# A change to a kernel

A Trainium2 kernel in Tile. Each change is traced through the code before it is run; then its result is given, and at the end why.

## The inputs

From the reference program:

~~~python
D_MODEL = 1024
BATCH = 1
SEQ = 512
DEPTH = 2
MEM_LEN = 256
GRID_W = 64
CHUNK = 128
Q_BLOCK = 128
EPS = 1e-6
GM_GROUPS = 4
GM_GROUP_DIM = 128
GM_WIDTH = GM_GROUPS * GM_GROUP_DIM
HEAD_DIM = 64
N_Q_HEADS = 8
N_KV_HEADS = 2
Q_PER_KV = N_Q_HEADS // N_KV_HEADS
ATT_WIDTH = N_Q_HEADS * HEAD_DIM
KV_WIDTH = N_KV_HEADS * HEAD_DIM
ROPE_THETA = 10000.0
MIX_WIDTH = GM_WIDTH + ATT_WIDTH
IN_WIDTH = 2 * GM_WIDTH + ATT_WIDTH + 2 * KV_WIDTH
SPLITS = (GM_WIDTH, 2 * GM_WIDTH, 2 * GM_WIDTH + ATT_WIDTH, 2 * GM_WIDTH + ATT_WIDTH + KV_WIDTH)
X_HEADS = 4
X_HEAD_DIM = D_MODEL // X_HEADS
N_EXPERTS = 16
EC_FACTOR = 2
EXPERT_FF = 1024
kernel_name = 'hybrid_gmlp_gqa_ec_encoder'
_drawn_inputs = setup_inputs
def setup_inputs(seed: int = 0) -> dict:
    key = jax.random.key(seed)
    ks = jax.random.split(key, 24)
    def nrm(k, shape, scale):
        return jax.random.normal(k, shape, jnp.float32) * scale
    def gain(k, shape):
        return 1.0 + 0.05 * jax.random.normal(k, shape, jnp.float32)
    L, D = DEPTH, D_MODEL
    return {
        'x': nrm(ks[0], (BATCH, SEQ, D), 1.0),
        'mem': nrm(ks[1], (BATCH, MEM_LEN, D), 1.0),
        'mix_norm_g': gain(ks[2], (L, D)),
        'w_in': nrm(ks[3], (L, D, IN_WIDTH), D ** -0.5),
        'gm_v_norm_g': gain(ks[4], (L, GM_WIDTH)),
        'gm_w_s': nrm(ks[5], (L, GM_GROUPS, CHUNK, CHUNK), CHUNK ** -0.5),
        'gm_b_s': gain(ks[6], (L, GM_GROUPS, CHUNK)),
        'q_norm_g': gain(ks[7], (L, HEAD_DIM)),
        'k_norm_g': gain(ks[8], (L, HEAD_DIM)),
        'branch_norm_g': gain(ks[9], (L, 2, GM_WIDTH)),
        'w_out': nrm(ks[10], (L, MIX_WIDTH, D), MIX_WIDTH ** -0.5),
        'xattn_norm_g': gain(ks[11], (L, D)),
        'mem_norm_g': gain(ks[12], (D,)),
        'xattn_w_q': nrm(ks[13], (L, D, D), D ** -0.5),
        'xattn_w_kv': nrm(ks[14], (L, D, 2 * D), D ** -0.5),
        'xattn_w_o': nrm(ks[15], (L, D, D), D ** -0.5),
        'ffn_norm_g': gain(ks[16], (L, D)),
        'w_router': nrm(ks[17], (L, D, N_EXPERTS), D ** -0.5),
        'w_gate': nrm(ks[18], (L, N_EXPERTS, D, EXPERT_FF), D ** -0.5),
        'w_up': nrm(ks[19], (L, N_EXPERTS, D, EXPERT_FF), D ** -0.5),
        'w_down': nrm(ks[20], (L, N_EXPERTS, EXPERT_FF, D), EXPERT_FF ** -0.5),
        'final_norm_g': gain(ks[21], (D,)),
    }
def setup_inputs(seed=0):
    import zlib
    import numpy as np
    out = dict(_drawn_inputs(seed))
    spreads = {}
    factors = {'xattn_norm_g': 5.971, 'mem_norm_g': 5.861, 'ffn_norm_g': 2.703}
    for name, (base, spread) in spreads.items():
        noise = np.random.default_rng([zlib.crc32(name.encode()), seed]).standard_normal(out[name].shape)
        drawn = base * np.exp(spread * noise) if base else spread * noise
        out[name] = jnp.asarray(drawn.astype(out[name].dtype))
    for name, factor in factors.items():
        out[name] = (out[name] * factor).astype(out[name].dtype)
    return out
~~~

## The kernel

This version passes the check below.

~~~python
import math
from contextlib import ExitStack
import numpy as np
import concourse.bass as bass
import concourse.mybir as mybir
F32 = mybir.dt.float32
F32R = mybir.dt.float32r
U32 = mybir.dt.uint32
I32 = mybir.dt.int32
BF16 = mybir.dt.bfloat16
AF = mybir.ActivationFunctionType
ALU = mybir.AluOpType
AX = mybir.AxisListType
PSUM = bass.MemoryType.PSUM
P = 128
D = 1024
S = 512
L = 2
M = 256
TT = S // P
KD = D // P
NE = 16
CAP = 64
FF = 1024
NH = 8
EPS = 1e-6
def build(tc, a, out):
    nc = tc.nc
    es = ExitStack()
    ent = es.enter_context
    def pool(stack, name, bufs=1, **kw):
        return stack.enter_context(tc.tile_pool(name=name, bufs=bufs, reuse_waits="tile", **kw))
    base = pool(es, "base")
    wk = pool(es, "wk", 2)
    RD, RM = 3, (11, 15)
    ring = [None]
    ps = ent(tc.tile_pool(name="ps", bufs=4, space=PSUM))
    def bank(tag):
        return ps.tile([P, 512], F32, name=tag, tag=tag, bufs=4)
    def slot(shape, dt, nm):
        return ring[0].tile(shape, dt, name=nm, tag="w")
    def load(src, b, c):
        t = slot([P, b, c], F32, "w")
        nc.sync.dma_start(t, src)
        return t
    def split_ps(p, hi, lo, col=None):
        if col is None:
            nc.scalar.activation(hi, p, AF.Copy)
            nc.vector.tensor_tensor(lo, p, hi.bitcast(F32), op=ALU.subtract)
        else:
            nc.scalar.activation(hi, p, AF.Copy, scale=col)
            nc.vector.scalar_tensor_tensor(lo, p, col, hi.bitcast(F32), op0=ALU.mult, op1=ALU.subtract)
    def mm3(o, lh, ll, rh, rl, start, stop):
        nc.tensor.matmul(o, lh, rh, start=start, stop=False)
        nc.tensor.matmul(o, lh, rl, start=False, stop=False)
        nc.tensor.matmul(o, ll, rh, start=False, stop=stop)
    def sumsq(dst, src, n):
        j = wk.tile([P, 1024], BF16, name="junk", tag="junk", bufs=1)
        nc.scalar.activation(j[:, 0:n], src, AF.Square, accum_out=dst)
    def rstd_from(dst, ssq, n):
        sh = list(ssq.shape)
        w = 1
        for d in sh[1:]:
            w *= d
        v = wk.tile(sh, F32, name="nv", tag=f"nv{w}")
        t = wk.tile(sh, F32, name="nt", tag=f"nt{w}")
        vec = nc.vector
        vec.tensor_scalar(v, ssq, 1.0 / n, EPS, op0=ALU.mult, op1=ALU.add)
        y = dst.bitcast(I32)
        vec.tensor_scalar(y, v.bitcast(I32), 1, None, op0=ALU.arith_shift_right)
        vec.tensor_scalar(y, y, -1, 0x5F3759DF, op0=ALU.mult, op1=ALU.add)
        vec.tensor_scalar(v, v, -0.5, None, op0=ALU.mult)
        for _ in range(3):
            vec.tensor_tensor(t, dst, dst, op=ALU.mult)
            vec.tensor_tensor(t, t, v, op=ALU.mult)
            vec.scalar_tensor_tensor(dst, t, 1.5, dst, op0=ALU.add, op1=ALU.mult)
    def x_stats():
        return (wk.tile([P, TT], F32, name="ssq_x", tag="ssq_x"), wk.tile([P, TT], F32, name="r_x", tag="r_x"))
    def tsl(t):
        return slice(t * P, (t + 1) * P)
    def nosync(after, before, why):
        tc.add_manual_dep(after.ins, before.ins.name,
                          mybir.DependencyInfo(mybir.DependencyClass.NoSync, mybir.DependencyReason.DATA), reason=why)
    x = base.tile([P, TT, D], F32, name="x")
    xin = a["x"].rearrange("(t p) d -> p t d", p=P)
    for t in range(TT):
        nc.sync.dma_start(x[:, t], xin[:, t])
    ident = base.tile([P, P], F32, name="ident")
    nc.scalar.dma_start(ident, a["cst"][:, 0:P])
    cols = base.tile([P, 80], F32, name="cols")
    nc.scalar.dma_start(cols, a["cols"])
    wrt = base.tile([P, L, KD, NE], F32, name="wrt")
    nc.scalar.dma_start(wrt, a["wrt"])
    ones = base.tile([P, 1], F32, name="ones")
    nc.vector.memset(ones, 1.0)
    C_MIX, C_XAT, C_FFN, C_BR, C_MEM, C_BS = 0, 16, 32, 48, 64, 72
    def col(base_, l, k):
        return cols[:, base_ + l * 8 + k:base_ + l * 8 + k + 1]
    nc.gpsimd.tensor_tensor(wrt, wrt, cols[:, C_FFN:C_FFN + 16].rearrange("p (l k) -> p l k", l=L)[:, :, :, None]
                            .broadcast_to([P, L, KD, NE]), op=ALU.mult)
    def x_transposed(hs, t):
        for half in range(2):
            p = bank("m")
            for kk in range(4):
                k = half * 4 + kk
                nc.tensor.transpose(p[:, tsl(kk)], x[:, t, tsl(k)], ident)
            p3 = p.rearrange("p (k s) -> p k s", k=4)
            split_ps(p3, hs[half][0][:, :, tsl(t)], hs[half][1][:, :, tsl(t)])
    def aT_tiles(aTp):
        return [(aTp.tile([P, 4, S], F32R, name="ah", tag="aT"), aTp.tile([P, 4, S], F32R, name="al", tag="aT"))
                for _ in range(2)]
    def stream(wp, src, c0, width, gain=None):
        kp = 2048 // width
        n = 512 // width
        v = src.rearrange("(k p) c -> p k c", p=P)
        nk = v.shape[1]
        for k0 in range(0, nk, kp):
            wt = load(v[:, k0:k0 + kp, c0:c0 + width], kp, width)
            yield from split_w(wp, wt, k0, gain)
    def split_sb(src, hi, lo, eng):
        nc.scalar.activation(hi, src, AF.Copy)
        eng.tensor_tensor(lo, src, hi.bitcast(F32), op=ALU.subtract)
    def split_w(wp, wt, k0, gain=None, eng=None):
        kp, width = wt.shape[1], wt.shape[2]
        n = 512 // width
        for s0 in range(0, kp, n):
            hi = wp.tile([P, n, width], F32R, name="wh", tag="wh")
            lo = wp.tile([P, n, width], F32R, name="wl", tag="wl")
            for i in range(n):
                if eng is not None:
                    split_sb(wt[:, s0 + i], hi[:, i], lo[:, i], eng)
                else:
                    split_ps(wt[:, s0 + i], hi[:, i], lo[:, i],
                             None if gain is None else col(gain[0], gain[1], k0 + s0 + i))
            yield [(k0 + s0 + i, hi[:, i], lo[:, i]) for i in range(n)]
    def tok_group(wp, tag, aT, src, c0, width, evac, gain=None, post=None):
        banks = [bank(tag) for _ in range(TT)]
        nk = src.shape[0] // P
        def mm(part, t):
            for k, wh, wl in part:
                h, lo = aT[k // 4]
                mm3(banks[t][:, 0:width], h[:, k % 4, tsl(t)], lo[:, k % 4, tsl(t)], wh, wl, k == 0, k == nk - 1)
        held = []
        for part in stream(wp, src, c0, width, gain):
            if post is not None and part[-1][0] >= nk - 2 * len(part):
                held += part
                if part[-1][0] < nk - 1:
                    continue
                part = held
                for t in range(TT + 1):
                    if t < TT:
                        mm(part, t)
                        evac(t, banks[t][:, 0:width])
                    if t > 0:
                        post(t - 1)
                return
            for one in part:
                for t in range(TT):
                    mm([one], t)
        for t in range(TT):
            evac(t, banks[t][:, 0:width])
    kvs = ExitStack()
    KV = None
    mem_src = a["mem"].rearrange("(t p) d -> p t d", p=P)
    def kv_tiles():
        return KV.tile([P, KD, M], F32, name="KT"), KV.tile([P, 2, D], F32, name="V")
    rm = base.tile([P, 2], F32, name="rm")
    def mem_transposed(mem, mTh, mTl, tmp=None):
        if tmp is None:
            ssm = wk.tile([P, 2], F32, name="ssm")
            for t in range(2):
                sumsq(ssm[:, t:t + 1], mem[:, t], D)
            rstd_from(rm, ssm, D)
        for t in range(2):
            nc.gpsimd.tensor_scalar(mem[:, t], mem[:, t], rm[:, t:t + 1], None, op0=ALU.mult)
        for k2 in range(KD // 2):
            p = bank("m")
            for i in range(2):
                for t in range(2):
                    nc.tensor.transpose(p[:, tsl(i * 2 + t)], mem[:, t, tsl(2 * k2 + i)], ident)
            for i in range(2):
                k = 2 * k2 + i
                ps_ = p[:, i * M:(i + 1) * M]
                if tmp is None:
                    split_ps(ps_, mTh[:, k], mTl[:, k], col(C_MEM, 0, k))
                else:
                    raw = tmp.tile([P, M], F32, name="mraw")
                    nc.scalar.activation(raw, ps_, AF.Copy, scale=col(C_MEM, 0, k))
                    split_sb(raw, mTh[:, k], mTl[:, k], nc.gpsimd)
    def kv_stream(wp, l, q):
        return stream(wp, a["xattn_w_kv"][l], q * 512, 512)
    def k_group(wp, n, mTs, KT, parts):
        ac = [bank("acc") for _ in range(4)]
        for part in parts:
            for k, wh, wl in part:
                for c in range(4):
                    mm3(ac[c][:, 0:M], wh[:, tsl(c)], wl[:, tsl(c)], mTs[0][:, k], mTs[1][:, k], k == 0, k == KD - 1)
        for c in range(4):
            nc.scalar.copy(KT[:, n * 4 + c], ac[c][:, 0:M])
    def v_group(wp, n, mTs, V, parts):
        ac = [bank("acc") for _ in range(2)]
        for part in parts:
            for k, wh, wl in part:
                for c in range(2):
                    mm3(ac[c], mTs[0][:, k, tsl(c)], mTs[1][:, k, tsl(c)], wh, wl, k == 0, k == KD - 1)
        for c in range(2):
            nc.scalar.copy(V[:, c, n * 512:(n + 1) * 512], ac[c])
    for l in range(L):
        dense = ExitStack()
        wp = pool(dense, f"wp{l}", 3)
        aTp = pool(dense, f"aT{l}", 4)
        s2 = ExitStack()
        if l == 0:
            KV = pool(kvs, "kv", side="right")
        ring[0] = pool(s2, f"ringd{l}", RD, side="right")
        atp = pool(s2, f"atp{l}", 2)
        s1 = ExitStack()
        at = pool(s1, f"at{l}")
        hT = aT_tiles(aTp)
        ssq, rx = x_stats()
        for t in range(TT):
            sumsq(ssq[:, t:t + 1], x[:, t], D)
            x_transposed(hT, t)
        rstd_from(rx, ssq, D)
        rows = at.tile([P, 768], F32, name="rows")
        nc.sync.dma_start(rows, a["rows"][:, l])
        wsT = at.tile([P, 4, P], F32, name="wsT")
        nc.sync.dma_start(wsT, a["wsT"][:, l * 4:(l + 1) * 4])
        rp = at.tile([P, 2, 2, TT, 64], F32, name="rp")
        for i in range(2):
            nc.sync.dma_start(rp[:, i], a["rope"])
        for i in range(2):
            for j in range(2):
                o0 = 512 + (2 * i + j) * 64
                nc.gpsimd.tensor_tensor(rp[:, i, j], rp[:, i, j],
                                        rows[:, None, o0:o0 + 64].broadcast_to([P, TT, 64]), op=ALU.mult)
        w_in = a["w_in"][l]
        gmix = (C_MIX, l)
        qd = at.tile([P, TT, 8, 2, 64], F32, name="qd", tag="qd")
        kd = at.tile([P, TT, 2, 2, 64], F32, name="kd")
        vv = at.tile([P, TT, P], F32, name="vv")
        sq = wk.tile([P, TT, 10], F32, name="sq")
        def qk_in(src, dst, nh, ssq, r):
            s3 = src.rearrange("p (h d) -> p h d", h=nh)
            j = at.tile([P, 8, 64], F32, name="rj", tag="rj", bufs=2)[:, 0:nh]
            nc.scalar.activation(j, s3, AF.Square, scale=r)
            nc.vector.tensor_scalar(dst[:, :, 0], s3, r, None, op0=ALU.mult)
            nc.vector.tensor_reduce(ssq, j, axis=AX.X, op=ALU.add)
        def rope(dst, nh, i, t):
            t1 = at.tile([P, 8, 64], F32, name="rt", tag="rj", bufs=2)[:, 0:nh]
            s = dst[:, :, 0]
            s4 = s.rearrange("p h (i two) -> p h i two", two=2)
            t4 = t1.rearrange("p h (i two) -> p h i two", two=2)
            st4 = rp[:, i, 1, t].rearrange("p (i two) -> p i two", two=2)
            for o in range(2):
                nc.gpsimd.tensor_tensor(t4[:, :, :, o], s4[:, :, :, 1 - o],
                                        st4[:, None, :, o].broadcast_to([P, nh, 32]), op=ALU.mult)
            nc.vector.tensor_tensor(s, s, rp[:, i, 0, t][:, None, :].broadcast_to([P, nh, 64]), op=ALU.mult)
            nc.gpsimd.tensor_tensor(dst[:, :, 1], s, t1, op=ALU.add)
            nc.vector.tensor_tensor(s, s, t1, op=ALU.add)
        def kv_evac(t, b):
            qk_in(b[:, 0:P], kd[:, t], 2, sq[:, t, 8:10], rx[:, t:t + 1])
            nc.scalar.activation(vv[:, t], b[:, P:M], AF.Copy, scale=rx[:, t:t + 1])
        tok_group(wp, "m", hT, w_in, 1536, 256, kv_evac, gmix)
        rk = wk.tile([P, TT, 2], F32, name="rk")
        rstd_from(rk, sq[:, :, 8:10], 64)
        for t in range(TT):
            nc.vector.tensor_tensor(kd[:, t, :, 0], kd[:, t, :, 0],
                                    rk[:, t][:, :, None].broadcast_to([P, 2, 64]), op=ALU.mult)
            rope(kd[:, t], 2, 1, t)
        ks = []
        for h in range(2):
            p = bank("m")
            for t in range(TT):
                nc.tensor.transpose(p[:, tsl(t)], kd[:, t, h].rearrange("p two d -> p (two d)"), ident)
            kh = at.tile([P, S], F32R, name="kh", bufs=2)
            kl = at.tile([P, S], F32R, name="kl", bufs=2)
            split_ps(p, kh, kl)
            ks.append((kh, kl))
        tok_group(wp, "acc", hT, w_in, 1024, 512,
                  lambda t, b: qk_in(b, qd[:, t], 8, sq[:, t, 0:8], rx[:, t:t + 1]), gmix,
                  post=lambda t: rope(qd[:, t], 8, 0, t))
        qsc = wk.tile([P, TT, 8], F32, name="qsc")
        rstd_from(qsc, sq[:, :, 0:8], 64)
        nqsc = wk.tile([P, TT, 8], F32, name="nqsc")
        nc.vector.tensor_scalar(nqsc, qsc, -0.125, None, op0=ALU.mult)
        nc.vector.tensor_scalar(qsc, qsc, 0.125, None, op0=ALU.mult)
        ath = atp.tile([P, 4, S], F32R, name="ath", tag="a2")
        atl = atp.tile([P, 4, S], F32R, name="atl", tag="a2")
        sqs = at.tile([P, S], F32, name="sqs")
        last_exp = [None]
        def q_stack(h):
            p = bank("m")
            for t in range(TT):
                nc.tensor.transpose(p[:, tsl(t)], qd[:, t, h].rearrange("p two d -> p (two d)"), ident)
            qs = at.tile([P, S], F32R, name="qs", bufs=2)
            nc.scalar.activation(qs, p, AF.Copy)
            nc.vector.tensor_tensor(qs[64:128], p[64:128], qs[64:128].bitcast(F32), op=ALU.subtract)
            return qs
        def probs(h, qs, t):
            kh, kl = ks[h // 4]
            s = bank("m")
            nc.tensor.matmul(s, qs[:, tsl(t)], kh, start=True, stop=False)
            nc.tensor.matmul(s, qs[:, tsl(t)], kl, start=False, stop=True)
            m = wk.tile([P, 1], F32, name="m", bufs=4)
            nc.vector.tensor_reduce(m, s, axis=AX.X, op=ALU.max)
            nb = wk.tile([P, 1], F32, name="nb", bufs=4)
            nc.vector.tensor_tensor(nb, m, nqsc[:, t, h:h + 1], op=ALU.mult)
            pt = at.tile([P, S], F32, name="P", bufs=7)
            rs = wk.tile([P, 1], F32, name="rs", bufs=4)
            last_exp[0] = nc.scalar.activation(pt, s, AF.Exp, bias=nb, scale=qsc[:, t, h:h + 1], accum_out=rs)
            ri = wk.tile([P, 1], F32, name="ri", bufs=4)
            nc.vector.reciprocal(ri, rs)
            nc.vector.tensor_scalar(pt, pt, ri, None, op0=ALU.mult)
            return pt
        def p_transposed(Ps, kt):
            p = bank("m")
            for t in range(TT):
                nc.tensor.transpose(p[:, tsl(t)], Ps[t][:, tsl(kt)], ident)
            o = at.tile([P, S], F32, name="PT", bufs=5)
            nc.scalar.copy(o, p)
            return o
        def pv_pair(hp, PTs):
            pv = bank("m")
            kvh = hp // 2
            for kt in range(TT):
                for i in range(2):
                    nc.tensor.matmul(pv[i * 64:(i + 1) * 64], vv[:, kt, kvh * 64:(kvh + 1) * 64], PTs[i][kt],
                                     start=kt == 0, stop=kt == TT - 1)
            if hp == 0:
                nc.scalar.activation(sqs, pv, AF.Square)
            else:
                sqt = at.tile([P, S], F32, name="sqt")
                nc.scalar.activation(sqt, pv, AF.Square)
                nc.gpsimd.tensor_tensor(sqs, sqs, sqt, op=ALU.add)
            split_ps(pv, ath[:, hp], atl[:, hp], col(C_BR, l, 4 + hp))
        prev, PTs = None, []
        for h in range(NH + 1):
            cur, PT = [], []
            qs = q_stack(h) if h < NH else None
            for t in range(TT):
                if h < NH:
                    cur.append(probs(h, qs, t))
                if h > 0:
                    PT.append(p_transposed(prev, t))
            if h > 0:
                PTs.append(PT)
                if h % 2 == 0:
                    pv_pair(h // 2 - 1, PTs[-2:])
            prev = cur
        last_exp = last_exp[0]
        v = at.tile([P, TT, S], F32, name="v")
        u = at.tile([P, TT, S], F32, name="u", tag="qd")
        ssv = wk.tile([P, TT], F32, name="ssv")
        tok_group(wp, "acc", hT, w_in, 512, 512,
                  lambda t, b: nc.vector.tensor_scalar(v[:, t], b, rx[:, t:t + 1], None, op0=ALU.mult), gmix)
        def gelu(dst, src, **kw):
            g = nc.scalar.activation(dst, src, AF.Gelu_apprx_tanh, **kw)
            nosync(g, last_exp, "one table switch")
        for t in range(TT):
            gelu(v[:, t], v[:, t])
            sumsq(ssv[:, t:t + 1], v[:, t], 512)
        tok_group(wp, "acc", hT, w_in, 0, 512, lambda t, b: gelu(u[:, t], b, scale=rx[:, t:t + 1]), gmix)
        rv = wk.tile([P, TT], F32, name="rv")
        rstd_from(rv, ssv, 512)
        for t in range(TT):
            nc.vector.scalar_tensor_tensor(v[:, t], v[:, t], rv[:, t:t + 1], rows[:, 0:512],
                                           op0=ALU.mult, op1=ALU.mult)
        r_at = wk.tile([P, TT], F32, name="r_at")
        pss = bank("m")
        for t in range(TT):
            nc.tensor.matmul(pss[:, t:t + 1], sqs[:, tsl(t)], ones, start=True, stop=True)
        rstd_from(r_at, pss[:, 0:TT], 512)
        def out_proj(tag, pair, r0, n, r, post=None):
            def evac(t, b):
                xs_ = x[:, t, n * 512:(n + 1) * 512]
                nc.vector.scalar_tensor_tensor(xs_, b, r[:, t:t + 1], xs_, op0=ALU.mult, op1=ALU.add)
            tok_group(wp, tag, [pair], a["w_out"][l][r0:r0 + 512], n * 512, 512, evac, post=post)
        ssg = wk.tile([P, TT], F32, name="ssg")
        r_gm = wk.tile([P, TT], F32, name="r_gm")
        gmh = aTp.tile([P, 4, S], F32R, name="gmh", tag="aT")
        gml = aTp.tile([P, 4, S], F32R, name="gml", tag="aT")
        for g in range(4):
            mx = bank("m")
            gs = tsl(g)
            nc.tensor.matmul(mx, wsT[:, g], v[:, :, gs], start=True, stop=True)
            nc.vector.scalar_tensor_tensor(u[:, :, gs], mx.rearrange("p (t c) -> p t c", t=TT),
                                           cols[:, C_BS + l * 4 + g:C_BS + l * 4 + g + 1], u[:, :, gs],
                                           op0=ALU.add, op1=ALU.mult)
        for g in range(4):
            p = bank("m")
            for t in range(TT):
                nc.tensor.transpose(p[:, tsl(t)], u[:, t, tsl(g)], ident)
            split_ps(p, gmh[:, g], gml[:, g], col(C_BR, l, g))
        for t in range(TT):
            sumsq(ssg[:, t:t + 1], u[:, t], 512)
        rstd_from(r_gm, ssg, 512)
        s1.close()
        out_proj("acc", (ath, atl), 512, 0, r_at)
        out_proj("acc", (ath, atl), 512, 1, r_at)
        if l == 0:
            mTs = [atp.tile([P, KD, M], F32R, name="mT", tag="a2") for _ in range(2)]
            mem_transposed(load(mem_src, 2, D), *mTs)
            KT, V = kv_tiles()
        out_proj("acc", (gmh, gml), 0, 0, r_gm)
        s3 = ExitStack()
        xb = pool(s3, f"xb{l}")
        hT = [(aTp.tile([P, 4, S], F32R, name="ah", tag="aT"), aTp.tile([P, 4, S], F32R, name="al", tag="aT")),
              (xb.tile([P, 4, S], F32R, name="ah1"), xb.tile([P, 4, S], F32R, name="al1"))]
        ssq, rx = x_stats()
        def x1_done(t):
            x_transposed(hT, t)
            sumsq(ssq[:, t:t + 1], x[:, t], D)
        out_proj("acc", (gmh, gml), 0, 1, r_gm, post=x1_done)
        rstd_from(rx, ssq, D)
        xsc = wk.tile([P, TT], F32, name="xsc")
        nc.vector.tensor_scalar(xsc, rx, 1.0 / 16.0, None, op0=ALU.mult)
        nxsc = wk.tile([P, TT], F32, name="nxsc")
        nc.vector.tensor_scalar(nxsc, rx, -1.0 / 16.0, None, op0=ALU.mult)
        if l == 0:
            for n in range(2):
                k_group(wp, n, mTs, KT, kv_stream(wp, 0, n))
        qh = xb.tile([P, KD, S], F32R, name="qh")
        ql = xb.tile([P, KD, S], F32R, name="ql")
        def q_group(n):
            ac = [bank("acc") for _ in range(4)]
            for part in stream(wp, a["xattn_w_q"][l], n * 512, 512, (C_XAT, l)):
                for k, wh, wl in part:
                    h, lo = hT[k // 4]
                    for c in range(4):
                        mm3(ac[c], wh[:, tsl(c)], wl[:, tsl(c)], h[:, k % 4], lo[:, k % 4], k == 0, k == KD - 1)
            for c in range(4):
                split_ps(ac[c], qh[:, n * 4 + c], ql[:, n * 4 + c])
        def scores(hp):
            Ps = []
            kk = []
            for i in range(2):
                h = 2 * hp + i
                hi = xb.tile([P, 2, M], F32R, name="kh", bufs=2)
                lo = xb.tile([P, 2, M], F32R, name="kl", bufs=2)
                split_ps(KT[:, 2 * h:2 * h + 2], hi, lo)
                kk.append((hi, lo))
            for t in range(TT):
                s = bank("m")
                for i in range(2):
                    h = 2 * hp + i
                    for c in range(2):
                        mm3(s[:, i * M:(i + 1) * M], qh[:, 2 * h + c, tsl(t)], ql[:, 2 * h + c, tsl(t)],
                            kk[i][0][:, c], kk[i][1][:, c], c == 0, c == 1)
                m = wk.tile([P, 2], F32, name="m2", bufs=4)
                nc.vector.tensor_reduce(m, s.rearrange("p (i m) -> p i m", i=2), axis=AX.X, op=ALU.max)
                nb = wk.tile([P, 2], F32, name="nb2", bufs=4)
                nc.vector.tensor_scalar(nb, m, nxsc[:, t:t + 1], None, op0=ALU.mult)
                pt = xb.tile([P, 2, M], F32, name="P", bufs=8)
                rs = wk.tile([P, 2], F32, name="rs2", bufs=4)
                for i in range(2):
                    nc.scalar.activation(pt[:, i], s[:, i * M:(i + 1) * M], AF.Exp, bias=nb[:, i:i + 1],
                                         scale=xsc[:, t:t + 1], accum_out=rs[:, i:i + 1])
                ri = wk.tile([P, 2], F32, name="ri2", bufs=4)
                nc.vector.reciprocal(ri, rs)
                for i in range(2):
                    nc.vector.tensor_scalar(pt[:, i], pt[:, i], ri[:, i:i + 1], None, op0=ALU.mult)
                Ps.append(pt)
            return Ps
        q_group(0)
        P0 = scores(0)
        q_group(1)
        P1 = scores(1)
        if l == 0:
            for n in range(2):
                v_group(wp, n, mTs, V, kv_stream(wp, 0, 2 + n))
        oT = []
        for hp, Ps in ((0, P0), (1, P1)):
            oh = aTp.tile([P, 4, S], F32R, name="oh", tag="aT")
            ol = aTp.tile([P, 4, S], F32R, name="ol", tag="aT")
            for i in range(2):
                h = 2 * hp + i
                Vh = xb.tile([P, 2, M], F32R, name="Vh", bufs=1)
                Vl = xb.tile([P, 2, M], F32R, name="Vl", bufs=1)
                split_ps(V[:, :, h * M:(h + 1) * M], Vh, Vl)
                PT = []
                for mt in range(2):
                    p = bank("m")
                    for t in range(TT):
                        nc.tensor.transpose(p[:, tsl(t)], Ps[t][:, i, tsl(mt)], ident)
                    ph = xb.tile([P, S], F32R, name="PTh", bufs=2)
                    pl = xb.tile([P, S], F32R, name="PTl", bufs=2)
                    split_ps(p, ph, pl)
                    PT.append((ph, pl))
                for c in range(2):
                    o = bank("acc")
                    for mt in range(2):
                        mm3(o, Vh[:, mt, tsl(c)], Vl[:, mt, tsl(c)], PT[mt][0], PT[mt][1], mt == 0, mt == 1)
                    split_ps(o, oh[:, 2 * i + c], ol[:, 2 * i + c])
            oT.append((oh, ol))
        s3.close()
        s2.close()
        if l == L - 1:
            kvs.close()
        rst = ExitStack()
        ring[0] = pool(rst, f"ringm{l}", RM[l], side="right")
        def o_evac(n):
            def f(t, b):
                xs_ = x[:, t, n * 512:(n + 1) * 512]
                nc.vector.tensor_tensor(xs_, b, xs_, op=ALU.add)
            return f
        tok_group(wp, "acc", oT, a["xattn_w_o"][l], 0, 512, o_evac(0))
        ssq, rx = x_stats()
        plg = bank("m")
        xt2 = pool(dense, f"x2t{l}")
        pos = (0, 2, 1, 3)
        def x2_done(t):
            x2t = xt2.tile([P, KD, P], F32, name="x2t")
            for half in range(2):
                p = bank("m")
                for kk in range(4):
                    nc.tensor.transpose(p[:, tsl(kk)], x[:, t, tsl(half * 4 + kk)], ident)
                cp = nc.scalar.copy if half == 0 else nc.vector.tensor_copy
                cp(x2t[:, half * 4:half * 4 + 4], p.rearrange("p (k s) -> p k s", k=4))
            j = pos[t]
            sumsq(ssq[:, j:j + 1], x[:, t], D)
            for k in range(KD):
                nc.tensor.matmul(plg[:, j * NE:(j + 1) * NE], x2t[:, k], wrt[:, l, k], start=k == 0, stop=k == KD - 1)
        tok_group(wp, "acc", oT, a["xattn_w_o"][l], 512, 512, o_evac(1), post=x2_done)
        dense.close()
        mo = ExitStack()
        kv_next = l + 1 < L
        if kv_next:
            wp2 = pool(mo, "wp_kv", 3)
            mem = load(mem_src, 2, D)
            mTs = [slot([P, KD, M], F32R, "mT") for _ in range(2)]
            wkv = a["xattn_w_kv"][l + 1].rearrange("(k p) c -> p k c", p=P)
            kvw = [[(k0, load(wkv[:, k0:k0 + 4, n * 512:(n + 1) * 512], 4, 512)) for k0 in (0, 4)] for n in range(3)]
        mp = pool(mo, f"mo{l}")
        iota = mp.tile([P, 513], F32, name="iota")
        nc.scalar.dma_start(iota, a["cst"][:, P:P + 513])
        gx = mp.tile([P, 8], F32, name="gx")
        ix = mp.tile([P, 8], F32, name="ix")
        rstd_from(rx, ssq, D)
        lg = mp.tile([P, TT, NE], F32, name="lg")
        sm = wk.tile([P, TT], F32, name="sm")
        def bc(v):
            return v[:, :, None].broadcast_to([P, TT, NE])
        nc.vector.tensor_tensor(lg, plg[:, 0:TT * NE].rearrange("p (t e) -> p t e", t=TT), bc(rx), op=ALU.mult)
        nc.vector.tensor_reduce(sm, lg, axis=AX.X, op=ALU.max)
        nc.vector.tensor_tensor(lg, lg, bc(sm), op=ALU.subtract)
        nc.scalar.activation(lg, lg, AF.Exp)
        nc.vector.tensor_reduce(sm, lg, axis=AX.X, op=ALU.add)
        nc.vector.reciprocal(sm, sm)
        nc.vector.tensor_tensor(lg, lg, bc(sm), op=ALU.mult)
        H = S // 2
        affT = mp.tile([2 * NE, H], F32, name="affT")
        pT = bank("m")
        for b in range(2):
            nc.tensor.transpose(pT[0:2 * NE, tsl(b)], lg[:, 2 * b:2 * b + 2].rearrange("p a e -> p (a e)"), ident)
        nc.vector.tensor_copy(affT, pT[0:2 * NE, 0:H])
        vals = mp.tile([2 * NE, CAP], F32, name="vals")
        idx = mp.tile([2 * NE, CAP], U32, name="idx")
        for r in range(CAP // 8):
            rs_ = slice(r * 8, (r + 1) * 8)
            nc.vector.max(vals[:, rs_], affT)
            nc.vector.max_index(idx[:, rs_], vals[:, rs_], affT)
            if r + 1 < CAP // 8:
                nc.vector.match_replace(affT, vals[:, rs_], affT, -1.0)
        vi = mp.tile([2 * NE, 2, 2, 2, CAP], F32, name="vi")
        for e in range(2):
            for rev in range(2):
                st = -1 if rev else 1
                nc.vector.tensor_copy(vi[:, 0, rev, e], vals[:, ::st])
                nc.vector.tensor_scalar(vi[:, 1, rev, e], idx[:, ::st], iota[0:2 * NE, 512:513], None, op0=ALU.add)
        pt = bank("m")
        for i in range(2):
            for rev in range(2):
                o0 = (2 * i + rev) * 2 * NE
                nc.tensor.transpose(pt[:, o0:o0 + 2 * NE], vi[:, i, rev].rearrange("p two s -> p (two s)"),
                                    ident[0:2 * NE, 0:2 * NE])
        ms = mp.tile([P, 4, 2, 8, 2], F32, name="ms")
        nc.vector.tensor_copy(ms, pt[:, 0:P].rearrange("p (f a j e) -> p f a j e", f=4, a=2, j=8))
        mk = mp.tile([P, 8, 2], F32, name="mk")
        va, vb, ia, ib = ms[:, 0, 0], ms[:, 1, 1], ms[:, 2, 0], ms[:, 3, 1]
        nc.vector.tensor_tensor(mk, va, vb, op=ALU.is_ge)
        nc.vector.tensor_tensor(ia, ia, ib, op=ALU.subtract)
        nc.vector.tensor_tensor(ia, ia, mk, op=ALU.mult)
        for e in range(2):
            sl = slice(e * 64, (e + 1) * 64)
            nc.vector.tensor_tensor(ix[sl], ia[sl, :, e], ib[sl, :, e], op=ALU.add)
        for e in range(2):
            sl = slice(e * 64, (e + 1) * 64)
            nc.vector.tensor_tensor(gx[sl], va[sl, :, e], vb[sl, :, e], op=ALU.max)
        wg_, wu_, wd_ = a["w_gate"][l], a["w_up"][l], a["w_down"][l]
        def wload(src, e, k0):
            return load(src[e].rearrange("(k p) c -> p k c", p=P)[:, k0:k0 + 2], 2, D)
        def one_hot(pr):
            o = mp.tile([P, S], F32R, name="oS", bufs=2)
            nc.vector.tensor_scalar(o, iota[:, 0:512], ix[:, pr:pr + 1], None, op0=ALU.is_equal)
            return o
        rsl = mp.tile([P, 8], F32, name="rsl")
        def gather(prs, src):
            n = len(prs)
            oG = mp.tile([P, TT, n, P], F32R, name="oG", tag="oG")
            xT = mp.tile([P, KD, n, P], F32, name="xT", tag="xT")
            p1 = bank("m")
            for i, pr in enumerate(prs):
                o = one_hot(pr)
                p = bank("m")
                for t in range(TT):
                    nc.tensor.transpose(p[:, tsl(t)], o[:, tsl(t)].bitcast(F32), ident)
                nc.scalar.copy(oG[:, :, i], p.rearrange("p (t s) -> p t s", t=TT))
            for i, pr in enumerate(prs):
                for t in range(TT):
                    j = pos[t]
                    nc.tensor.matmul(p1[:, i:i + 1], oG[:, t, i].bitcast(F32), rx[:, j:j + 1], start=t == 0, stop=t == TT - 1)
            nc.vector.tensor_copy(rsl[:, prs[0]:prs[0] + n], p1[:, 0:n])
            def step(k):
                xkh = mp.tile([P, TT, P], F32R, name="xkh", bufs=2)
                xkl = mp.tile([P, TT, P], F32R, name="xkl", bufs=2)
                nc.scalar.activation(xkh, src[:, :, tsl(k)], AF.Copy)
                (nc.vector if pr == 0 else nc.gpsimd).tensor_tensor(xkl, src[:, :, tsl(k)], xkh.bitcast(F32), op=ALU.subtract)
                p = bank("m")
                w = n * P
                for t in range(TT):
                    for i, hsrc in enumerate((xkh, xkl)):
                        nc.tensor.matmul(p[:, 0:w], hsrc[:, t], oG[:, t].rearrange("p i s -> p (i s)"),
                                         start=(t == 0 and i == 0), stop=(t == TT - 1 and i == 1))
                nc.scalar.activation(xT[:, k], p[:, 0:w].rearrange("p (i s) -> p i s", i=n), AF.Copy, scale=col(C_FFN, l, k))
            return xT, step
        def kv_split(ws):
            for k0, wt in ws:
                yield from split_w(wp2, wt, k0, eng=nc.gpsimd)
        if kv_next:
            mem_transposed(mem, *mTs, tmp=wp2)
            KT, V = kv_tiles()
            for n in range(2):
                k_group(wp2, n, mTs, KT, kv_split(kvw[n]))
            v_group(wp2, 0, mTs, V, kv_split(kvw[2]))
        xs = mp.tile([P, TT, D], F32, name="xs")
        for t in range(TT):
            nc.scalar.copy(xs[:, t], x[:, t])
        groups = [[0], [1, 2], [3, 4], [5, 6], [7]]
        where = {pr: (g, i) for g, prs in enumerate(groups) for i, pr in enumerate(prs)}
        xT, step = gather(groups[0], x)
        step(0)
        for pr in range(NE // 2):
            ee = (2 * pr, 2 * pr + 1)
            g, i2 = where[pr]
            rs1 = rsl[:, pr:pr + 1]
            accs = [[bank("acc") for _ in range(2)] for _ in range(2)]
            for k0 in range(0, KD, 2):
                ws = {}
                for e in range(2):
                    for gi, src in enumerate((wg_, wu_)):
                        ws[gi, e] = wload(src, ee[e], k0)
                for kk in range(2):
                    k = k0 + kk
                    if pr == 0 and k + 1 < KD:
                        step(k + 1)
                    for gi in range(2):
                        for n in range(2):
                            for e in range(2):
                                nc.tensor.matmul(accs[gi][n][e * 64:(e + 1) * 64], xT[:, k, i2, e * 64:(e + 1) * 64],
                                                 ws[gi, e][:, kk, n * 512:(n + 1) * 512], start=k == 0, stop=k == KD - 1)
            if pr == groups[g][-1] and g + 1 < len(groups):
                xT, step = gather(groups[g + 1], xs)
                for k in range(KD):
                    step(k)
            hs = mp.tile([P, 2, 512], F32, name="hs")
            hTt = mp.tile([P, 8, P], F32, name="hTt")
            for n in range(2):
                nc.scalar.activation(hs[:, n], accs[0][n], AF.Silu, scale=rs1)
                nc.vector.scalar_tensor_tensor(hs[:, n], accs[1][n], rs1, hs[:, n], op0=ALU.mult, op1=ALU.mult)
                p = bank("m")
                for j in range(4):
                    nc.tensor.transpose(p[:, tsl(j)], hs[:, n, tsl(j)], ident)
                nc.vector.tensor_copy(hTt[:, n * 4:(n + 1) * 4], p.rearrange("p (j s) -> p j s", j=4))
            if pr == 0 and kv_next:
                v_group(wp2, 1, mTs, V, kv_split([(k0, load(wkv[:, k0:k0 + 4, 3 * 512:2048], 4, 512)) for k0 in (0, 4)]))
            ys = [bank("acc") for _ in range(2)]
            for k0 in range(0, KD, 2):
                wd = [wload(wd_, ee[e], k0) for e in range(2)]
                for kk in range(2):
                    k = k0 + kk
                    for n in range(2):
                        for e in range(2):
                            nc.tensor.matmul(ys[n][e * 64:(e + 1) * 64], hTt[:, k, e * 64:(e + 1) * 64],
                                             wd[e][:, kk, n * 512:(n + 1) * 512], start=k == 0, stop=k == KD - 1)
            yy = []
            oS = one_hot(pr)
            for n in range(2):
                yh = mp.tile([P, 512], F32R, name="yh", bufs=2)
                yl = mp.tile([P, 512], F32R, name="yl", bufs=2)
                split_ps(ys[n], yh, yl, gx[:, pr:pr + 1])
                yy.append((yh, yl))
            for t in range(TT):
                for n in range(2):
                    o = bank("m")
                    nc.tensor.matmul(o, oS[:, tsl(t)], yy[n][0], start=True, stop=False)
                    nc.tensor.matmul(o, oS[:, tsl(t)], yy[n][1], start=False, stop=True)
                    xs_ = x[:, t, n * 512:(n + 1) * 512]
                    nc.vector.tensor_tensor(xs_, o, xs_, op=ALU.add)
        mo.close()
        rst.close()
    fin = ExitStack()
    fp = pool(fin, "fin", 2)
    fg = fp.tile([P, D], F32, name="fg", bufs=1)
    nc.scalar.dma_start(fg, a["fg"])
    ssq, rx = x_stats()
    for t in range(TT):
        sumsq(ssq[:, t:t + 1], x[:, t], D)
    rstd_from(rx, ssq, D)
    for t in range(TT):
        o = fp.tile([P, D], F32, name="o")
        nc.vector.scalar_tensor_tensor(o, x[:, t], rx[:, t:t + 1], fg, op0=ALU.mult, op1=ALU.mult)
        nc.sync.dma_start(out.rearrange("(t p) d -> p t d", p=P)[:, t], o)
    fin.close()
    es.close()
_BIG = ("w_in", "w_out", "xattn_w_q", "xattn_w_kv", "xattn_w_o", "w_gate", "w_up", "w_down")
def host_arrays(inp):
    f = np.float32
    g = {k: np.asarray(v) for k, v in inp.items()}
    arr = {k: np.ascontiguousarray(g[k]) for k in _BIG}
    arr["x"] = np.ascontiguousarray(g["x"].reshape(S, D))
    arr["mem"] = np.ascontiguousarray(g["mem"].reshape(M, D))
    def cols(v):
        return v.reshape(-1, P).T
    arr["cols"] = np.ascontiguousarray(np.concatenate(
        [cols(g["mix_norm_g"]), cols(g["xattn_norm_g"]), cols(g["ffn_norm_g"]), cols(g["branch_norm_g"]),
         cols(g["mem_norm_g"]), cols(g["gm_b_s"])], axis=1))
    qk = []
    for l in range(L):
        for v in (g["q_norm_g"][l], g["k_norm_g"][l]):
            qk += [v, v.reshape(32, 2)[:, ::-1].reshape(64)]
    row = np.stack([np.concatenate([g["gm_v_norm_g"][l]] + qk[4 * l:4 * l + 4]) for l in range(L)])
    arr["rows"] = np.ascontiguousarray(np.broadcast_to(row, (P,) + row.shape))
    arr["fg"] = np.ascontiguousarray(np.broadcast_to(g["final_norm_g"], (P, D)))
    arr["wsT"] = np.ascontiguousarray(g["gm_w_s"].transpose(3, 0, 1, 2).reshape(P, L * 4, P))
    arr["wrt"] = np.ascontiguousarray(g["w_router"].reshape(L, KD, P, NE).transpose(2, 0, 1, 3))
    t = np.arange(S)
    fr = np.exp((-math.log(10000.0) * np.arange(16, dtype=f) / f(16)).astype(f)).astype(f)
    ang = np.concatenate([(t // 64).astype(f)[:, None] * fr, (t % 64).astype(f)[:, None] * fr], axis=1)
    c, s = np.cos(ang).astype(f), np.sin(ang).astype(f)
    c2 = np.repeat(c, 2, axis=1)
    s2 = np.stack([-s, s], axis=-1).reshape(S, 64)
    rope = np.stack([c2, s2]).reshape(2, TT, P, 64).transpose(2, 0, 1, 3)
    arr["rope"] = np.ascontiguousarray(rope.astype(f))
    cst = np.zeros((P, 641), f)
    cst[:, 0:128] = np.eye(P, dtype=f)
    cst[:, 128:640] = np.arange(512, dtype=f)
    cst[NE:, 640] = S // 2
    arr["cst"] = cst
    return arr
def kernel(**inputs):
    import concourse.bacc as bacc
    import concourse.tile as tile
    from concourse.bass_utils import run_bass_kernel_spmd
    arr = host_arrays(inputs)
    nc = bacc.Bacc("TRN2", target_bir_lowering=False, num_devices=1)
    a = {k: nc.dram_tensor("i_" + k, v.shape, mybir.dt.from_np(v.dtype), kind="ExternalInput").ap()
         for k, v in arr.items()}
    out = nc.dram_tensor("o_x", (S, D), F32, kind="ExternalOutput").ap()
    with tile.TileContext(nc) as tc:
        build(tc, a, out)
    r = run_bass_kernel_spmd(nc, [{"i_" + k: v for k, v in arr.items()}], core_ids=[0])
    return r.results[0]["o_x"].reshape(1, S, D)
~~~

## The check

Each version is built for the chip and then run in the instruction-level simulator with its race detector on. The run must end, and the outputs must be finite and agree with the reference within bounds. A version can fail by a data race, a semaphore race, a deadlock, NaN or inf, wrong values, a read of memory that it has not written, or a refusal by the build. The simulator fills memory that was never written with NaN and refuses most reads of bytes that still belong to an earlier tile. Tile gives a tile its slot at its first write; tiles of one tag take their slots in the order in which the code first writes them, while other ready work may be reordered; a deadlock over slots is found when the kernel is built.

## Change 1, to the kernel above

~~~diff
--- before.py
+++ after.py
@@ -36,7 +36,11 @@
     ring = [None]
     ps = ent(tc.tile_pool(name="ps", bufs=4, space=PSUM))
     def bank(tag):
-        return ps.tile([P, 512], F32, name=tag, tag=tag, bufs=4)
+        return ps.tile([P, 512], F32, name=tag, tag=tag, bufs=4 if tag == "acc" else 2)
+    turn = [0]
+    def bank2():
+        turn[0] ^= 1
+        return bank("ms"[turn[0]])
     def slot(shape, dt, nm):
         return ring[0].tile(shape, dt, name=nm, tag="w")
     def load(src, b, c):
@@ -100,7 +104,7 @@
                             .broadcast_to([P, L, KD, NE]), op=ALU.mult)
     def x_transposed(hs, t):
         for half in range(2):
-            p = bank("m")
+            p = bank2()
             for kk in range(4):
                 k = half * 4 + kk
                 nc.tensor.transpose(p[:, tsl(kk)], x[:, t, tsl(k)], ident)
@@ -174,7 +178,7 @@
         for t in range(2):
             nc.gpsimd.tensor_scalar(mem[:, t], mem[:, t], rm[:, t:t + 1], None, op0=ALU.mult)
         for k2 in range(KD // 2):
-            p = bank("m")
+            p = bank2() if tmp is None else bank("acc")
             for i in range(2):
                 for t in range(2):
                     nc.tensor.transpose(p[:, tsl(i * 2 + t)], mem[:, t, tsl(2 * k2 + i)], ident)
@@ -299,7 +303,7 @@
             return qs
         def probs(h, qs, t):
             kh, kl = ks[h // 4]
-            s = bank("m")
+            s = bank("s")
             nc.tensor.matmul(s, qs[:, tsl(t)], kh, start=True, stop=False)
             nc.tensor.matmul(s, qs[:, tsl(t)], kl, start=False, stop=True)
             m = wk.tile([P, 1], F32, name="m", bufs=4)
@@ -334,20 +338,21 @@
                 nc.scalar.activation(sqt, pv, AF.Square)
                 nc.gpsimd.tensor_tensor(sqs, sqs, sqt, op=ALU.add)
             split_ps(pv, ath[:, hp], atl[:, hp], col(C_BR, l, 4 + hp))
-        prev, PTs = None, []
+        PTs, prev, qs = [], None, q_stack(0)
         for h in range(NH + 1):
-            cur, PT = [], []
-            qs = q_stack(h) if h < NH else None
+            cur, PT, nqs = [], [], None
             for t in range(TT):
                 if h < NH:
                     cur.append(probs(h, qs, t))
+                if t == 1 and h + 1 < NH:
+                    nqs = q_stack(h + 1)
                 if h > 0:
                     PT.append(p_transposed(prev, t))
             if h > 0:
                 PTs.append(PT)
                 if h % 2 == 0:
                     pv_pair(h // 2 - 1, PTs[-2:])
-            prev = cur
+            prev, qs = cur, nqs
         last_exp = last_exp[0]
         v = at.tile([P, TT, S], F32, name="v")
         u = at.tile([P, TT, S], F32, name="u", tag="qd")
@@ -381,14 +386,14 @@
         gmh = aTp.tile([P, 4, S], F32R, name="gmh", tag="aT")
         gml = aTp.tile([P, 4, S], F32R, name="gml", tag="aT")
         for g in range(4):
-            mx = bank("m")
+            mx = bank2()
             gs = tsl(g)
             nc.tensor.matmul(mx, wsT[:, g], v[:, :, gs], start=True, stop=True)
             nc.vector.scalar_tensor_tensor(u[:, :, gs], mx.rearrange("p (t c) -> p t c", t=TT),
                                            cols[:, C_BS + l * 4 + g:C_BS + l * 4 + g + 1], u[:, :, gs],
                                            op0=ALU.add, op1=ALU.mult)
         for g in range(4):
-            p = bank("m")
+            p = bank2()
             for t in range(TT):
                 nc.tensor.transpose(p[:, tsl(t)], u[:, t, tsl(g)], ident)
             split_ps(p, gmh[:, g], gml[:, g], col(C_BR, l, g))
@@ -432,8 +437,7 @@
             for c in range(4):
                 split_ps(ac[c], qh[:, n * 4 + c], ql[:, n * 4 + c])
         def scores(hp):
-            Ps = []
-            kk = []
+            Ps, kk = [], []
             for i in range(2):
                 h = 2 * hp + i
                 hi = xb.tile([P, 2, M], F32R, name="kh", bufs=2)
@@ -441,7 +445,7 @@
                 split_ps(KT[:, 2 * h:2 * h + 2], hi, lo)
                 kk.append((hi, lo))
             for t in range(TT):
-                s = bank("m")
+                s = bank("s")
                 for i in range(2):
                     h = 2 * hp + i
                     for c in range(2):
@@ -506,13 +510,13 @@
             return f
         tok_group(wp, "acc", oT, a["xattn_w_o"][l], 0, 512, o_evac(0))
         ssq, rx = x_stats()
-        plg = bank("m")
+        plg = bank("s")
         xt2 = pool(dense, f"x2t{l}")
         pos = (0, 2, 1, 3)
         def x2_done(t):
             x2t = xt2.tile([P, KD, P], F32, name="x2t")
             for half in range(2):
-                p = bank("m")
+                p = bank2()
                 for kk in range(4):
                     nc.tensor.transpose(p[:, tsl(kk)], x[:, t, tsl(half * 4 + kk)], ident)
                 cp = nc.scalar.copy if half == 0 else nc.vector.tensor_copy
@@ -599,10 +603,10 @@
             n = len(prs)
             oG = mp.tile([P, TT, n, P], F32R, name="oG", tag="oG")
             xT = mp.tile([P, KD, n, P], F32, name="xT", tag="xT")
-            p1 = bank("m")
+            p1 = bank2()
             for i, pr in enumerate(prs):
                 o = one_hot(pr)
-                p = bank("m")
+                p = bank2()
                 for t in range(TT):
                     nc.tensor.transpose(p[:, tsl(t)], o[:, tsl(t)].bitcast(F32), ident)
                 nc.scalar.copy(oG[:, :, i], p.rearrange("p (t s) -> p t s", t=TT))
@@ -616,7 +620,7 @@
                 xkl = mp.tile([P, TT, P], F32R, name="xkl", bufs=2)
                 nc.scalar.activation(xkh, src[:, :, tsl(k)], AF.Copy)
                 (nc.vector if pr == 0 else nc.gpsimd).tensor_tensor(xkl, src[:, :, tsl(k)], xkh.bitcast(F32), op=ALU.subtract)
-                p = bank("m")
+                p = bank2()
                 w = n * P
                 for t in range(TT):
                     for i, hsrc in enumerate((xkh, xkl)):
@@ -668,7 +672,7 @@
             for n in range(2):
                 nc.scalar.activation(hs[:, n], accs[0][n], AF.Silu, scale=rs1)
                 nc.vector.scalar_tensor_tensor(hs[:, n], accs[1][n], rs1, hs[:, n], op0=ALU.mult, op1=ALU.mult)
-                p = bank("m")
+                p = bank2()
                 for j in range(4):
                     nc.tensor.transpose(p[:, tsl(j)], hs[:, n, tsl(j)], ident)
                 nc.vector.tensor_copy(hTt[:, n * 4:(n + 1) * 4], p.rearrange("p (j s) -> p j s", j=4))
@@ -692,7 +696,7 @@
                 yy.append((yh, yl))
             for t in range(TT):
                 for n in range(2):
-                    o = bank("m")
+                    o = bank2()
                     nc.tensor.matmul(o, oS[:, tsl(t)], yy[n][0], start=True, stop=False)
                     nc.tensor.matmul(o, oS[:, tsl(t)], yy[n][1], start=False, stop=True)
                     xs_ = x[:, t, n * 512:(n + 1) * 512]
~~~

### Trace

1. The hunks in order.
   - `bank`: tag "acc" keeps 4 slots, every other tag gets 2. `bank2` is new and alternates `"ms"[turn[0]]`, so it gives "s" first, then "m".
   - `x_transposed`: "m" becomes `bank2()`.
   - `mem_transposed`: `bank2()` when `tmp is None`, otherwise "acc".
   - `probs`: the scores go to "s".
   - The head loop: `q_stack(0)` moves before the loop, and `q_stack(h + 1)` is issued at t == 1.
   - Spatial mix `mx`, and the transposes of `u`: `bank2()`.
   - `scores`: the list initialisers are merged, and `s` takes tag "s".
   - `plg`: tag "s". `x2_done`: `bank2()`.
   - `gather`: `p1`, `p` and the `p` of `step` use `bank2()`.
   - The expert transposes and the combine `o`: `bank2()`.
   - Lines that still say `bank("m")`: `q_stack`, `p_transposed`, `pv_pair`, `pss`, `pT`, `pt`. One call also passes the tag by argument: `tok_group(wp, "m", hT, w_in, 1536, 256, kv_evac, gmix)`.

2. PSUM space. Each tile is [128, 512] fp32, 2048 bytes per partition, which is one bank. Tags acc 4, m 2 and s 2 make 8 banks, and the Trainium skill's PSUM page gives 8 per partition. The earlier total was 4 + 4. Space closes.

3. `x_transposed` at layer 0, t = 0: half 0 takes "s", half 1 takes "m". Each bank is filled by four transposes, read by the `split_ps` pair and released. Over t = 0..3 each tag is used four times in turn with 2 slots, and no bank outlives its own split. This closes with `split_ps(p3, ...)`.

4. The head loop. At h = 0, `qs` is `q_stack(0)`. At t = 1, `nqs = q_stack(1)`. At h = 7, h + 1 < 8 is false, so `nqs` is None. At h = 8, `probs` is guarded by `h < NH`. Is there a name read too early? `prev, qs = cur, nqs` hands over the right head each time. The tag "qs" has 2 slots: `q_stack(h + 1)` uses the slot of head h - 1, whose last reader `probs(h-1, qs, 3)` was issued in the previous trip. "P" has 7 slots. At trip h, P number 3 of the current head is the eighth counting four of `prev`, but `p_transposed(prev, t)` reads all four of `prev`. P(h, t=3) therefore needs a `prev` tile freed.

5. That count needs resolving: `p_transposed(prev, 0..3)` must all finish before any `prev` tile frees. `p_transposed(prev, 3)` is written after `probs(h, qs, 3)`, whose `pt` waits. Does it depend on it? It needs a "PT" slot and a bank of "m" only. The score matmuls of t = 3 write "s", and slot 2 of that tag frees once the exp of t = 1 has read it, so PE is not held there. The exp that writes `pt` can stay behind the ready copy of the transposed block, because ready work may be reordered. The changed tags leave that dependency as it was, so no cycle is closed here.

6. Now the call that passes "m" by argument. `tok_group` begins `banks = [bank(tag) for _ in range(TT)]`, four tiles of tag "m", and this tag now has `bufs=4 if tag == "acc" else 2`, so 2 slots. Are the four live together? With `post` None the loop is `for one in part: for t in range(TT): mm([one], t)`, and the evacuation `for t in range(TT): evac(t, banks[t][:, 0:width])` comes after all parts.

7. By hand. The width is 256, so `kp = 2048 // 256 = 8` and `n = 2`: one load and `for s0 in range(0, 8, 2)`, four parts holding k = 0-1, 2-3, 4-5, 6-7. Part 0, k = 0: t = 0 first-writes banks[0] into slot 0 of "m", and t = 1 first-writes banks[1] into slot 1. Then t = 2 first-writes banks[2], which needs a released slot. The earlier "m" tile of `x_transposed` is not the obstacle, since it is released by its split.

8. When does banks[0] release? Its last readers are in `kv_evac(0, ...)`, through `qk_in` and the copy to `vv`. These read the finished sum, so they depend on the matmuls of k = 7 at t = 0, the last with stop.

9. Could a reordering scheduler run all eight k for t = 0 and 1 first, evacuate, and then do t = 2 and 3? That needs the weights of part 3, k = 6 and 7. `split_w` takes `wp.tile([P, n, width], F32R, name="wh", tag="wh")` from `wp = pool(dense, f"wp{l}", 3)`, so there are 3 slots for "wh" and 3 for "wl". Parts 0, 1 and 2 fill them. Part 3 waits for part 0's `wh` to be released, and that release depends on all its readers, among them the matmuls of k = 0 and 1 at t = 2 and t = 3.

10. The cycle, closed on every schedule:
    - first write of banks[2] waits for the release of banks[0] or banks[1];
    - that release waits for `kv_evac`, which waits for k = 7 at t = 0 or 1;
    - k = 7 waits for part 3's `wh`;
    - part 3's `wh` waits for the release of part 0's `wh`;
    - that waits for k = 0 at t = 2, which writes banks[2].

    Does "s" help? No: the tag is fixed at "m" by the argument. Before the change the four slots of "m" let all four banks be held, so the cycle did not exist.

11. Remaining places. `plg` holds one "s" slot from `x2_done` until the logits are read, and the other "s" slot serves the alternating transposes, which release at once. In `gather` with n = 2, `p1` has one tag and the two `p` tiles take the other tag and then its own: two slots at most. `mem_transposed` with `tmp` takes "acc" once the o-projection has evacuated. `pT` and `pt` are single "m" tiles. The other four-bank groups, such as `q_group`, `k_group` and the gate/up accumulators, all use "acc" with 4 slots. All these operands stay fp32 PSUM tiles read by VectorE or ScalarE, as the PSUM page of the Trainium skill allows.

12. Weighing. The key/value projection of layer 0 asks for four live banks from a tag with two slots, and the three-slot weight ring removes the escape by reordering. This is met while slots are assigned, before any value is computed. The forecast is a slot deadlock found by the build; nothing else found competes with it.

Verdict before the run: it deadlocks (chance of passing: 3 in 100).

### Result

The version deadlocked.

~~~text
DeadlockException: Deadlock detected!
Tile m_199 (needed by I-215, InstMatmult from kernel.py::58) is waiting for a slot of tag 'm' (without tag= or offset=, a tile's tag is its name) of pool 'ps' (bufs=2); all of that tag's slots are held by m_197, m_198.
Tile wh_293 (needed by I-295, InstActivation from kernel.py::55) is waiting for a slot of tag 'wh' (without tag= or offset=, a tile's tag is its name) of pool 'wp0' (bufs=3); all of that tag's slots are held by wh_203, wh_233, wh_263.
Tile w_1368 (needed by I-1369, InstDMACopy from kernel.py::48) is waiting for a slot of tag 'w' (without tag= or offset=, a tile's tag is its name) of pool 'ringd0' (bufs=3); all of that tag's slots are held by w_201, w_409, w_475.
If the tiles on a line above must be live at the same time, raise bufs= for their tag or give some of them another tag.
  line 764, in kernel: with tile.TileContext(nc) as tc:
~~~

## Trying a fix

Step 10's cycle: `m_199` is banks[2], `m_197` and `m_198` banks[0] and [1]; `wh_293` is part 3, behind three held slots. `pv` hides likewise: two `m` banks wait for `PT` (five slots), which only `pv`, queued behind `p_transposed(prev, 3)`, frees. Both belong on "acc".

~~~diff
--- before.py
+++ after.py
@@ -266,5 +266,5 @@
             qk_in(b[:, 0:P], kd[:, t], 2, sq[:, t, 8:10], rx[:, t:t + 1])
             nc.scalar.activation(vv[:, t], b[:, P:M], AF.Copy, scale=rx[:, t:t + 1])
-        tok_group(wp, "m", hT, w_in, 1536, 256, kv_evac, gmix)
+        tok_group(wp, "acc", hT, w_in, 1536, 256, kv_evac, gmix)
         rk = wk.tile([P, TT, 2], F32, name="rk")
         rstd_from(rk, sq[:, :, 8:10], 64)
@@ -326,5 +326,5 @@
             return o
         def pv_pair(hp, PTs):
-            pv = bank("m")
+            pv = bank("acc")
             kvh = hp // 2
             for kt in range(TT):
~~~

Four "acc" slots hold the whole projection, and `kv_evac` frees them before the query group. `pv` then gets an "acc" bank while blocks 1 and 2 of the second head fill "m"; its first products free two `PT` slots. PSUM stays at 4 + 2 + 2 banks. The remaining risk is a tight wait in the head loop, where `P` has 7 slots; each tag's later banks depend only on earlier work, so a pass is likely. Chance of passing: 88 in 100.

The patched version passed the check.

The run confirms that the two moves to "acc" together pass; nothing was run on a chip. No run tried the first move without the `pv` line, so no run shows the deadlock over `pv`. The patch cures the fault. Banks of the key/value and query projections, and `pv` and the value projection, now queue for one tag. The forecast's "depend only on earlier work" is false: kt = 3's bank waits for `pv`, written later.

## Why change 1 failed

A tile takes its slot at its first write, in code order within its tag, and keeps it until its last use; the check states the first half. A group whose sums stay open together therefore needs as many slots as it has banks, whichever caller names the tag. Here the three-slot `wh` ring keeps the four sums open: part 3 waits for part 0's weights, which all four banks must read. Before the change, tag "m" had four slots, which held all four banks of the key/value projection. The same four also held the head loop's waiting blocks and `pv`.

On a chip. The build stops while the instructions are being ordered, so no program exists and nothing reaches a chip.

The trace in hindsight. Steps 7 to 10 decided it. Step 1's list of lines that still say `bank("m")` is short by two: the `ks` transposes and the cross-attention `PT` transposes.

Step 5, "no cycle is closed here", is false by the code. In trip h = 2, "PT" has five slots: four tiles of trip h = 1 and one new. The banks for kt = 1 and 2 fill "m" while their copies wait for `pv`, which is first written after the bank for kt = 3. This second deadlock follows from the code but no run shows it: the first one stopped the build. In the patched version `pv` takes an "acc" bank, so it no longer queues behind them.

To carry over. When a PSUM tag loses slots, recount every group that stays live under it, including callers that pass the tag as an argument. Also recount accumulators first written after other tiles of that tag whose copies wait on them.
